# A change to a kernel

A Trainium2 kernel in raw Bass. Each change is traced through the code before it is run; then its result is given, and at the end why.

## The inputs

From the reference program:

~~~python
D_MODEL = 1024
BATCH = 1
SEQ = 512
DEPTH = 2
DEC_BATCH = 8
DEC_SEQ = 8
PAST_LEN = 512
PAGE_SIZE = 128
N_MIXERS = 2
N_FOX_LAYERS = (DEPTH + 1) // 2
N_MLSTM_LAYERS = DEPTH // 2
FOX_HEADS = 16
FOX_HEAD_DIM = D_MODEL // FOX_HEADS
FOX_Q_BLOCK = 128
FOX_IN = 3 * D_MODEL + FOX_HEADS
MLSTM_HEADS = 8
MLSTM_DV = D_MODEL // MLSTM_HEADS
MLSTM_DK = MLSTM_DV // 2
MLSTM_CHUNK = 64
MLSTM_IN = 2 * MLSTM_HEADS * MLSTM_DK + 2 * D_MODEL + 2 * MLSTM_HEADS
MOE_GROUPS = 4
MOE_EXPERTS_PER_GROUP = 8
MOE_EXPERTS = MOE_GROUPS * MOE_EXPERTS_PER_GROUP
MOE_TOP_K = 2
MOE_HIDDEN = 256
RMS_EPS = 1e-6
F32 = jnp.float32
kernel_name = 'hybrid_fox_mlstm_hmoe_step'
~~~

The reference program's inputs, by name, type and shape:

~~~text
x_prompt: float32 [1, 512, 1024]
x_sample: float32 [8, 8, 1024]
cache_k: float32 [1, 40, 128, 16, 64]
cache_v: float32 [1, 40, 128, 16, 64]
cache_logf: float32 [1, 40, 128, 16]
page_table: int32 [8, 4]
state_C: float32 [1, 8, 8, 64, 128]
state_n: float32 [1, 8, 8, 64]
state_m: float32 [1, 8, 8]
norm_mix: float32 [2, 1024]
norm_ffn: float32 [2, 1024]
norm_final: float32 [1024]
fox_w_in: float32 [1, 1024, 3088]
fox_b_f: float32 [1, 16]
fox_w_out: float32 [1, 1024, 1024]
mlstm_w_in: float32 [1, 1024, 3088]
mlstm_b_i: float32 [1, 8]
mlstm_b_f: float32 [1, 8]
mlstm_head_norm: float32 [1, 8, 128]
mlstm_w_out: float32 [1, 1024, 1024]
moe_w_group: float32 [2, 1024, 4]
moe_b_group: float32 [2, 4]
moe_w_router: float32 [2, 1024, 32]
moe_b_router: float32 [2, 32]
moe_w_gate: float32 [2, 32, 1024, 256]
moe_w_up: float32 [2, 32, 1024, 256]
moe_w_down: float32 [2, 32, 256, 1024]
~~~

## The kernel

This version passes the check below. Parts that the changes do not touch are left out, as marked.

~~~python
from contextlib import ExitStack
import numpy as np
import concourse.bass as bass
from concourse import mybir
F32 = mybir.dt.float32
I32 = mybir.dt.int32
U32 = mybir.dt.uint32
ALU = mybir.AluOpType
ACT = mybir.ActivationFunctionType
AX = mybir.AxisListType.X
P = 128
D = 1024
KC = D // P
PROMPT, SB, SS = 512, 8, 8
SAMP = SB * SS
NT = PROMPT // P + 1
TOK = PROMPT + SAMP
ROWS = [P] * (NT - 1) + [SAMP]
FH, FD = 16, 64
PAIRS = FH // 2
PAGE, NPAGE = 128, 4
PAST = PAGE * NPAGE
MH, MK, MV = 8, 64, 128
MPAIRS = MH // 2
# ... lines 25 to 48 left out
FOX_AT, FOX_W = {}, 0
# ... lines 50 to 79 left out
    def __init__(self, eng, sem, base=0):
        self.eng, self.sem, self.base, self.n = eng, sem, base, 0
# ... lines 82 to 89 left out
def trunk(nc, i, o):
    with ExitStack() as ctx:
        def lasting(name):
            return ctx.enter_context(nc.semaphore(name))
# ... lines 94 to 96 left out
        def sem(name):
            while len(taken) <= len(phases):
                taken.append([])
            taken[len(phases)].append(name)
            return sets[len(phases) % 2][len(taken[len(phases)]) - 1]
        def sb(name, shape, dt=F32, where=ctx):
            return where.enter_context(nc.sbuf_tensor(name, shape, dt))
        ps = ctx.enter_context(nc.psum_tensor("ps", [P, 8, 512], F32))
        psf = ps[:].rearrange("p b n -> p (b n)")
        ps2 = ps[:].rearrange("p (c b) n -> p c (b n)", b=2)
        h_dram = [nc.dram_tensor(f"h_rows{n}", (TOK, D), F32, kind="Internal").ap() for n in range(2)]
        y_dram = nc.dram_tensor("expert_rows", (2 * TOK, D), F32, kind="Internal").ap()
        negc_dram = nc.dram_tensor("negc_rows", (FH, PROMPT), F32, kind="Internal").ap()
# ... lines 110 to 112 left out
        x = sb("x", [P, NT, D])
        rows = sb("rows", [P, NT, D])
# ... lines 115 to 124 left out
        ident = const("ident")
        passed = lasting("passed")
        def alone(eng):
            eng.sem_inc(passed, 1)
        filled = lasting("filled")
        def fill_rows(sp):
# ... lines 131 to 136 stand in the diff
                pe.matmul(ps[:, bank, :], ident, const("ones")[:, 0:512], start=True, stop=True)
        def log_sigmoid_act(act, neg_abs, e, u, lnu, bent, rounded, logged):
# ... lines 139 to 154 left out
        def fox():
            dx = ExitStack()
            pages = sb("pages", [1, SB * NPAGE], I32, where=dx)
            arena = sb("fox_arena", [P, FOX_W], where=dx)
            def part(name, w=None):
                at, full = FOX_AT[name]
                return arena[:, at:at + (w or full)]
            qT = part("qT").rearrange("p (c t) -> p c t", c=PAIRS)
            kT = part("kT").rearrange("p (c t) -> p c t", c=PAIRS)
# ... lines 164 to 170 stand in the diff
            n = (t + 1) * P
            sp.dma_start(tri[:, (p + 1) % 2, :, TRI[t]:TRI[t] + n],
                         negc_dram[2 * p:2 * p + 2, 0:n].unsqueeze(0).broadcast_to([P, 2, n])).then_inc(landed, 16)
        def mask_rows(pool, tri, p, t, masked):
            own = tri[:, (p + 1) % 2, :, TRI[t] + t * P:TRI[t] + (t + 1) * P]
            pool.tensor_tensor(own, own, const("neg_causal").unsqueeze(1).broadcast_to([P, 2, P]), ALU.add).then_inc(masked, 1)
        def fox_project(pages, arena, qT, kT, v, tri):
# ... lines 178 to 181 left out
            negp = flat[0:FH, SB * (PAST + SS):SB * (PAST + SS) + PROMPT]
            knat = rows
            late = FOX_AT["kpg"][0]
            wblk = arena[:, late:late + 3 * KC * 512].rearrange("p (r c n) -> p r c n", r=3, c=KC)
            late += 3 * KC * 512
            z, neg_abs, e, u, lnu = (arena[0:FH, late + n * TOK:late + (n + 1) * TOK] for n in range(5))
            lf = lnu
            late += 5 * TOK
            lfs = arena[0:FH, late:late + 2 * (PAST + SS)].rearrange("p (u t) -> p u t", u=2)
            late += 2 * (PAST + SS)
            lf_nat = arena[:, late:late + NT * FH].rearrange("p (n h) -> p n h", h=FH)
            late += NT * FH
            lf_pages = arena[:, late:late + SB * NPAGE * FH].rearrange("p (n h) -> p n h", h=FH)
            late += SB * NPAGE * FH
            wf = arena[:, late:late + KC * FH].rearrange("p (c h) -> p c h", c=KC)
            late += KC * FH
            bf = arena[0:FH, late:late + 1]
            assert late < FOX_AT["tri"][0] + FOX_AT["tri"][1] // 2
# ... lines 200 to 203 left out
            w_in = [sem(f"fw_in{s}") for s in range(3)]
# ... lines 205 to 208 left out
            past_in, past_turned, past_kept = lasting("past_in"), sem("past_turned"), sem("past_kept")
# ... lines 210 to 215 left out
            def load_gain(eng, layer, k, landed):
                g = i["norm_ffn" if k else "norm_mix"]
                eng.dma_start(gains[:, 2 * layer + k, :], g[layer, :].rearrange("(p c) -> p c", c=KC)).then_inc(landed, 16)
            def load_block(sp, k):
                b = BLOCKS[k]
                sp.dma_start(wblk[:, k % 3], w_view[:, :, b * 512:b * 512 + 512]).then_inc(w_in[k % 3], 16)
            def sp_(sp):
                for n in range(L):
                    sp.dma_start(x[:, n, :], i["x_prompt"][0, n * P:(n + 1) * P, :]).then_inc(x_in[n], 16)
                sp.dma_start(x[0:SAMP, L, :], i["x_sample"].rearrange("b s d -> (b s) d")).then_inc(x_in[L], 16)
                sp.dma_start(wf, w_view[:, :, 3 * D:3 * D + FH]).then_inc(wf_in, 16)
# ... lines 227 to 276 left out
            def keys(pe, g):
                pe.wait_ge(w_in[g // 4], 16)
# ... lines 279 to 298 left out
            def pe_(pe):
# ... lines 300 to 314 left out
                for g in range(PAIRS):
# ... lines 316 to 321 left out
                    if g == 4:
                        pe.wait_ge(past_in, 16 * SB * NPAGE)
# ... lines 324 to 327 left out
                pe.wait_ge(k_kept, PAIRS)
                pe.wait_ge(past_kept, SB)
                for m in range(2 * L):
                    blk, n = divmod(m, L)
                    if n == 0:
                        pe.wait_ge(w_in[(2 + blk) % 3], 16 * (1 + blk))
# ... lines 334 to 349 left out
                for g in range(PAIRS):
                    pe.wait_ge(w_in[(4 + g // 4) % 3], 32)
# ... lines 352 to 361 left out
            def keep_values(eng, m):
                who = m % 2
                if m < 2 * L:
                    blk, n = divmod(m, L)
                    eng.wait_ge(v_done, m + 1)
                    dst, src = v[:, n, blk * 512:blk * 512 + 512], ps[:, m % 4, :]
                else:
                    blk = m - 2 * L
                    eng.wait_ge(v_done, 2 * L + 1)
                    dst, src = v[0:SAMP, L, blk * 512:blk * 512 + 512], ps[blk * SAMP:(blk + 1) * SAMP, blk, :]
                if who:
                    eng.tensor_copy(dst, src).then_inc(v_kept[1], 1)
                else:
                    eng.activation(dst, src, ACT.Copy).then_inc(v_kept[0], 1)
            def act_(act):
                act.dma_start(cst[:, 0:P], i["consts"][:, 0:P]).then_inc(ident_in, 16)
                load_gain(act, 0, 0, gain_in)
                act.dma_start(pages[:], i["page_table"].rearrange("(o b) n -> o (b n)", o=1)).then_inc(pages_in, 16)
# ... lines 380 to 395 left out
            def dve_(dve):
                dve.memset(sq[:], 1.0).then_inc(zeroed, 1)
                ch = Chain(dve, own)
                def mean(n):
                    dve.wait_ge(squared, n + 1)
                    dve.tensor_scalar(ms[:, n:n + 1], sq[:, n:n + 1], 1.0 / D, EPS, ALU.mult, ALU.add).then_inc(meaned, 1)
# ... lines 402 to 426 left out
                dve.tensor_tensor_scan(negp, const("ones", FH)[:, 0:PROMPT], lf[:, 0:PROMPT], 0.0,
# ... lines 428 to 431 left out
                for b in range(SB):
                    if b >= 2:
                        dve.wait_ge(negs_ready, b - 1)
                    ch.step(dve.tensor_copy(lfs[:, b % 2, PAST:], lf[:, PROMPT + b * SS:PROMPT + (b + 1) * SS]))
# ... lines 436 to 450 left out
                        keep_keys(n)
            phases.append(dict(sp=sp_, pool=pool_, pe=pe_, act=act_, dve=dve_))
# ... lines 453 to 459 stand in the diff
            tri = part("tri").rearrange("p (u h k) -> p u h k", u=2, h=2)
            spread = part("spread")
            sc = part("sc").rearrange("p (u k) -> p u k", u=6)
            flat = rows[:].rearrange("p n d -> p (n d)")
            pT = flat[:, 0:2 * QT_ * PROMPT].rearrange("p (h k q) -> p h k q", h=2, k=QT_)
            pa = ExitStack()
            negm = sb("pa_negmax", [P, 2 * STEPS], where=pa)
            rsum = sb("pa_sum", [P, 2 * STEPS], where=pa)
            rinv = sb("pa_inv", [P, 2 * STEPS], where=pa)
# ... lines 469 to 484 stand in the diff
            tri_in = [[sem(f"tri_in{u}_{t}") for t in range(QT_)] for u in range(2)]
            masked, s_done, m_done = sem("pa_masked"), sem("pa_s_done"), sem("pa_m_done")
            p_ready, t_done, t_kept = sem("pa_p_ready"), sem("pa_t_done"), [sem("pa_t_kept_a"), sem("pa_t_kept_v")]
# ... lines 488 to 494 stand in the diff
            dt_done, dt_kept, dts_kept, zero_d = sem("dt_done"), sem("dt_kept"), sem("dts_kept"), sem("d_zero")
            do_done, dinverted, do_kept, dot_done, dot_kept = (sem("do_done"), sem("d_inverted"), sem("do_kept"),
                                                               sem("dot_done"), sem("dot_kept"))
            PREP = 6
            def sp_(sp):
                def pair_rows(p):
                    for t in range(QT_):
                        if p >= 2:
                            sp.wait_ge(m_done, 2 * (QT_ * (p - 2) + t + 1))
                        tri_rows(sp, tri, p, t, tri_in[p % 2][t])
                def past_rows(b):
                    if b >= 2:
                        sp.wait_ge(dtopped, b - 1)
                    sp.dma_start(dbias[:, b % 2, 0:PAST], negs_dram[:, b, :].unsqueeze(1).broadcast_to([FH, SS, PAST])
                                 ).then_inc(db_in[b % 2], 16)
                pair_rows(1)
                sp.dma_start(negS, negs_new_dram.unsqueeze(1).broadcast_to([FH, SS, SB * SS])).then_inc(dec_in, 16)
                for p in range(2, PAIRS):
                    pair_rows(p)
                    if p - 2 < NPAGE:
# ... lines 515 to 530 stand in the diff
                        pool.wait_ge(tri_in[p % 2][t], 16 * ((p + 1) // 2))
                        mask_rows(pool, tri, p, t, masked)
                masks(1)
                for p in range(2, PAIRS):
                    masks(p)
                    if p - 2 < NPAGE:
                        load_page(pool, i["cache_v"], vpg[0], pages, 0, p - 2, v_in[0])
                pool.wait_ge(masked, QT_ * (PAIRS - 1))
                ch = Chain(pool, dec_own)
                ch(pool.memset(qbd, 0.0))
                for h in range(2):
                    r = slice(h * FD, (h + 1) * FD)
                    for j in range(2):
                        at = 16 * j + 8 * h
                        ch(pool.tensor_copy(qbd[r, :, j:PAIRS:2, at:at + SS].rearrange("d b g s -> d g b s"),
                                            qT[r, j:PAIRS:2, PROMPT:TOK].rearrange("d g (b s) -> d g b s", s=SS)))
# ... lines 547 to 552 stand in the diff
                    pool.tensor_tensor(dbias[:, b % 2, PAST:].rearrange("p (c s) -> p c s", s=SS),
                                       const("dec_mask")[:, b * SAMP:(b + 1) * SAMP].rearrange("p (c s) -> p c s", s=SS),
                                       negS[:, b * SS:(b + 1) * SS].unsqueeze(1).broadcast_to([P, SB, SS]), ALU.add
# ... lines 556 to 565 stand in the diff
                    pe.wait_ge(m_done, 2 * (s - 1))
                for h in range(2):
                    r = slice(h * FD, (h + 1) * FD)
                    mm = pe.matmul(ps[:, 2 * (s % 2) + h, 0:(t + 1) * P], qT[r, p, t * P:(t + 1) * P], kT[r, p, 0:(t + 1) * P],
                                   start=True, stop=True)
                mm.then_inc(s_done, 1)
            def turn_weights(pe, s):
                t = s % QT_
                for h in range(2):
# ... lines 575 to 577 left out
                    for k in range(t + 1):
                        mm = pe.transpose(ps[:, 4 + h, k * P:(k + 1) * P], sc[:, (2 * s + h) % 6, k * P:(k + 1) * P], ident)
                    mm.then_inc(t_done, 1)
            def values(pe, p):
                for h in range(2):
                    pe.wait_ge(t_kept[h], QT_ * (p + 1))
                if p:
                    pe.wait_ge(o_kept, p)
                for k in range(QT_):
                    for h in range(2):
                        mm = pe.matmul(ps[h * FD:(h + 1) * FD, 6, k * P:PROMPT], v[:, k, (2 * p + h) * FD:(2 * p + h + 1) * FD],
                                       pT[:, h, k, k * P:PROMPT], start=(k == 0), stop=(k == QT_ - 1))
                mm.then_inc(pv_done, 1)
                pe.wait_ge(inverted, p + 1)
                for t in range(QT_):
                    for h in range(2):
                        n = 2 * (QT_ * p + t) + h
                        mm = pe.matmul(ps[h * FD:(h + 1) * FD, 7, t * P:(t + 1) * P], rinv[:, n:n + 1].broadcast_to([P, FD]),
                                       ident, start=True, stop=True)
                mm.then_inc(rb_done, 1)
            def d_turn_keys(pe, b, pairs):
                for p in pairs:
                    n = PAIRS * b + p
# ... lines 601 to 607 stand in the diff
                if b:
                    pe.wait_ge(dot_kept, 2 * b)
                else:
                    pe.wait_ge(o_kept, PAIRS)
                for g in range(NPAGE):
                    pe.transpose(ps[:, 6, g * P:(g + 1) * P], pr[:, b % 2, g * P:(g + 1) * P], ident)
                pe.transpose(ps[0:SAMP, 7, 0:P], pr[:, b % 2, PAST:W], ident).then_inc(dt_done, 1)
# ... lines 615 to 626 stand in the diff
            def d_scores(pe, b):
                for u in range(2):
                    pe.wait_ge(kt_kept[u], 4 * b + 4)
                if b:
                    pe.wait_ge(dtopped, b)
                else:
                    pe.wait_ge(dec_own, PREP)
                    for h in range(2):
                        pe.wait_ge(t_kept[h], STEPS)
# ... lines 636 to 642 left out
            def d_turn_out(pe, b):
                pe.wait_ge(do_kept, b + 1)
                for t in range(2):
                    mm = pe.transpose(ps[:, 6, t * P:(1 + t) * P], d_o[:, t * P:(t + 1) * P], ident)
                mm.then_inc(dot_done, 1)
            def pe_(pe):
                scores(pe, 0)
# ... lines 650 to 663 stand in the diff
                    if b < SB:
                        d_turn_keys(pe, b, range(4, PAIRS))
# ... lines 666 to 671 left out
            def keep_turned(eng, s, h):
                p, t = divmod(s, QT_)
                eng.wait_ge(t_done, 2 * s + h + 1)
                if p and t == 0:
                    eng.wait_ge(pv_done, p)
                dst = pT[:, h, 0:t + 1, t * P:(t + 1) * P]
                src = ps[:, 4 + h, 0:(t + 1) * P].rearrange("p (k q) -> p k q", q=P)
                if h:
                    eng.tensor_copy(dst, src).then_inc(t_kept[1], 1)
                else:
                    eng.activation(dst, src, ACT.Copy).then_inc(t_kept[0], 1)
            def act_(act):
                def soft(s):
                    t = s % QT_
                    for h in range(2):
                        n = 2 * s + h
                        act.wait_ge(m_done, n + 1)
                        act.activation(sc[:, n % 6, 0:(t + 1) * P], sc[:, n % 6, 0:(t + 1) * P], ACT.Exp, bias=negm[:, n:n + 1],
                                       scale=-1.0, accum_out=rsum[:, n:n + 1]).then_inc(p_ready, 1)
                def keep_spread(p):
                    act.wait_ge(rb_done, p + 1)
                    if p:
                        act.wait_ge(o_kept, p)
                    act.activation(spread, ps[:, 7, :], ACT.Copy).then_inc(rb_kept, 1)
                for s in range(STEPS + 3):
                    if 2 <= s < STEPS + 2:
# ... lines 698 to 702 left out
                def d_keep_keys(b, p):
                    act.wait_ge(kt_done, PAIRS * b + p + 1)
                    if p == 0:
                        if b:
                            act.wait_ge(ds_done, b)
                        else:
                            act.wait_ge(pv_done, PAIRS)
                    act.activation(KT_[:, p, :], ps[:, p % 4, :], ACT.Copy).then_inc(kt_kept[0], 1)
                def d_soft(b):
                    act.wait_ge(dtopped, b + 1)
                    act.activation(pr[:, b % 2, :], pr[:, b % 2, :], ACT.Exp, bias=dnegtop[:, b:b + 1], scale=-1.0,
                                   accum_out=dtotal[:, b:b + 1]).then_inc(dp_ready, 1)
                def d_keep_weights(b):
                    act.wait_ge(dt_done, b + 1)
                    if b:
                        act.wait_ge(do_done, b)
# ... lines 719 to 732 left out
            def dve_(dve):
                def maximum(s):
# ... lines 735 to 738 left out
                    dve.wait_ge(s_done, s + 1)
                    for h in range(2):
# ... lines 741 to 743 left out
                        dve.tensor_tensor_reduce(sc[:, n % 6, 0:w], ps[:, 2 * (s % 2) + h, 0:w], tri[:, (p + 1) % 2, h, TRI[t]:TRI[t] + w],
                                                 -1.0, -NEG, ALU.add, ALU.min, negm[:, n:n + 1]).then_inc(m_done, 1)
# ... lines 746 to 749 left out
                def output(p):
                    dve.wait_ge(rb_kept, p + 1)
                    dve.tensor_tensor(turned[:, p, 0:PROMPT], ps[:, 6, :], spread, ALU.mult).then_inc(o_kept, 1)
                for s in range(STEPS + 3):
                    if 2 <= s < STEPS + 2:
# ... lines 755 to 757 left out
                    if s < STEPS:
# ... lines 759 to 761 left out
                dve.memset(prT[SAMP:P, NPAGE, :], 0.0).then_inc(zero_d, 1)
                dve.wait_ge(zero_d, 1)
                def d_keep_keys(b, p):
# ... lines 765 to 770 stand in the diff
                    dve.wait_ge(db_ready, b + 1)
                    dve.wait_ge(db_in[b % 2], 16 * (b // 2 + 1))
                    if b >= 2:
                        dve.wait_ge(dt_done, b - 1)
                    dve.tensor_tensor_reduce(pr[:, b % 2, :], psf[:, 4 * 512:4 * 512 + W], dbias[:, b % 2, :], -1.0, -NEG,
                                             ALU.add, ALU.min, dnegtop[:, b:b + 1]).then_inc(dtopped, 1)
# ... lines 777 to 779 left out
                def d_keep_new_weights(b):
                    dve.wait_ge(dt_done, b + 1)
                    if b:
                        dve.wait_ge(do_done, b)
                    dve.tensor_copy(prT[0:SAMP, NPAGE, :], ps[0:SAMP, 7, 0:P]).then_inc(dts_kept, 1)
                def d_keep_out(b):
                    dve.wait_ge(do_done, b + 1)
# ... lines 787 to 790 left out
                def d_place(b):
                    dve.wait_ge(dot_done, b + 1)
                    for h in range(2):
                        r = slice(h * FD, (h + 1) * FD)
                        src = ps[r, 6, SS * h:SS * h + SS]
                        src = bass.AP(src.tensor, src.offset, [src.ap[0], [32, 4], [P + 16, 2], [1, SS]])
                        dve.tensor_copy(turned[r, :, PROMPT + b * SS:PROMPT + (b + 1) * SS].rearrange("d (g t) q -> d g t q", t=2),
                                        src).then_inc(dot_kept, 1)
# ... lines 799 to 814 left out
                    if b < SB:
                        d_maximum(b)
                d_place(SB - 1)
            phases.append(dict(sp=sp_, pool=pool_, pe=pe_, act=act_, dve=dve_))
            pa.close()
        def out_and_experts(layer, w_dram):
            tag = f"moe{layer}_"
            mx = ExitStack()
            gain = gains[:, 2 * layer + 1, :]
            L = NT - 1
            SLOTS = 3
            gu = [sb(tag + f"gu{s}", [P, 2, 2, KC, HID], where=mx) for s in range(SLOTS)]
            wd = [sb(tag + f"wd{s}", [P, 2, 2, D], where=mx) for s in range(SLOTS - 1)]
            wd.append(rows[:, 0:4, :].rearrange("p (h m) d -> p h m d", h=2))
            w = gu[2][:].rearrange("p h k c n -> p (h k c n)").rearrange("p (c d) -> p c d", d=D)
            xT = rows[:, L, :].rearrange("p (c t) -> p c t", t=P)
            spare = turned[:].rearrange("p c t -> p (c t)")
            xg, y = (spare[:, k * D:(k + 2) * D].rearrange("p (s d) -> p s d", s=2) for k in (0, 2))
            sg, hid = spare[:, 4 * D:4 * D + HID], spare[:, 4 * D + HID:4 * D + 2 * HID]
            wr = sb(tag + "wr", [P, KC, SLOT], where=mx)
# ... lines 835 to 855 left out
            more_row = sb(tag + "more_row", [P, 2, MORE // 2], U32, where=mx)
            held = [gu[n // 4][:].rearrange("p h k c n -> p (h k c n)")[:, n % 4 * 2 * D:(n % 4 + 1) * 2 * D] for n in range(NT)]
# ... lines 858 to 864 stand in the diff
            cleared_, wr_in, lg_done, lT_kept, lg_turned = (sem(tag + "cleared"), sem(tag + "wr_in"), sem(tag + "lg_done"),
                                                            sem(tag + "lT_kept"), sem(tag + "lg_turned"))
            own, to_exp, exped = sem(tag + "own"), sem(tag + "to_exp"), sem(tag + "exped")
            both_ready, rank_done, sel_ready, src_done = sem(tag + "both"), sem(tag + "rank"), sem(tag + "sel"), sem(tag + "src")
# ... lines 869 to 871 left out
            x_in = [lasting(tag + f"x_in{u}") for u in range(2)]
            y_out = [lasting(tag + f"y_out{u}") for u in range(2)]
# ... lines 874 to 879 left out
            more_w, more_x = sem(tag + "more_w"), lasting(tag + "more_x")
            more_out = lasting(tag + "more_out")
# ... lines 882 to 884 left out
            def load_gate_up(sp, p):
                for half in range(2):
                    for k, name in enumerate(("moe_w_gate", "moe_w_up")):
                        sp.dma_start(gu[p % SLOTS][:, half, k],
                                     i[name][layer, 2 * p + half].rearrange("(p c) n -> p c n", c=KC)).then_inc(gu_in[p % SLOTS], 16)
            def load_gate_up_part(sp, p, u):
                cs = slice(u * KC // 2, (u + 1) * KC // 2)
                for half in range(2):
                    for k, name in enumerate(("moe_w_gate", "moe_w_up")):
                        sp.dma_start(gu[p % SLOTS][:, half, k, cs, :],
                                     i[name][layer, 2 * p + half].rearrange("(p c) n -> p c n", c=KC)[:, cs, :]).then_inc(fine_in[p][u], 16)
            def wait_gate_up(pe, p, c):
# ... lines 897 to 899 left out
                elif c == 0:
                    pe.wait_ge(gu_in[p % SLOTS], 64 * sum(q not in FINE for q in range(p % SLOTS, p + 1, SLOTS)))
            def load_down(sp, p):
                for half in range(2):
                    sp.dma_start(wd[p % SLOTS][:, half],
                                 i["moe_w_down"][layer, 2 * p + half].rearrange("(p c) n -> p c n", c=2)).then_inc(down_in[p % SLOTS], 16)
            def keep_row_tile(sp, n):
# ... lines 907 to 913 stand in the diff
                sp.dma_start(wr[:, :, GROUPS:LG], i["moe_w_router"][layer].rearrange("(p c) n -> p c n", c=KC)).then_inc(wr_in, 16)
                sp.dma_start(lb[0:GROUPS, :], i["moe_b_group"][layer:layer + 1, :].rearrange("a n -> n a"), allow_slow_non_contiguous=True).then_inc(wr_in, 16)
                sp.dma_start(lb[GROUPS:LG, :], i["moe_b_router"][layer:layer + 1, :].rearrange("a n -> n a"), allow_slow_non_contiguous=True).then_inc(wr_in, 16)
# ... lines 917 to 928 left out
                for p in range(SLOTS, STATIC + 1):
# ... lines 930 to 933 left out
                    elif p < STATIC:
# ... lines 935 to 940 left out
                with sp.If(live > 0):
                    for q in range(MORE // 2):
                        with sp.If(live > 2 * q):
                            sp.wait_ge(y_done, STATIC + q)
                            for half in range(2):
                                e = sp.value_load(ctl[0:1, 2 * q + half:2 * q + half + 1], min_val=0, max_val=EXP - 1)
                                for k, name in enumerate(("moe_w_gate", "moe_w_up")):
                                    sp.dma_start(gu[0][:, half, k], i[name][layer, bass.ds(e, 1)].rearrange("a (p c) n -> p (a c) n", c=KC)
# ... lines 949 to 952 left out
                for n in range(NT):
                    sp.dma_start(held[n][0:ROWS[n], :], y_dram[2 * n * P:2 * (n * P + ROWS[n]), :].rearrange("(p j) d -> p (j d)", j=2)
                                 ).then_inc(back_in[layer][n], 16)
            def rows_of(k, p):
                return row[:, k, p:p + 1] if p < STATIC else more_row[:, k, p - STATIC:p - STATIC + 1]
            def gather(pool, p, s, landed):
                pool.indirect_dma_start(xg[:, s, :], None, h_dram[layer], bass.IndirectOffsetOnAxis(ap=rows_of(0, p), axis=0),
# ... lines 960 to 965 left out
            def pool_(pool):
# ... lines 967 to 985 left out
                with pool.If(live > 0):
                    for q in range(MORE // 2):
                        with pool.If(live > 2 * q):
                            pool.wait_ge(xt_done, STATIC + q)
                            gather(pool, STATIC + q, 0, more_x)
                            scatter(pool, STATIC + q, 0, more_out)
# ... lines 992 to 998 stand in the diff
                        for half in range(2):
                            mm = pe.matmul(ps[:, 2 * n + half, :], turned[:, c, n * P:(n + 1) * P],
# ... lines 1001 to 1004 left out
                for c in range(KC):
                    for half in range(2):
                        mm = pe.matmul(ps[half * SAMP:(half + 1) * SAMP, half, :], turned[:, c, PROMPT:TOK],
                                       w[:, c, half * 512:half * 512 + 512], start=(c == 0), stop=(c == KC - 1))
                mm.then_inc(multiplied, 1)
            def flip(pe, n):
# ... lines 1011 to 1014 left out
                elif n < L:
# ... lines 1016 to 1018 left out
                for c in range(KC):
                    mm = pe.transpose(ps2[:, (1, 2, 1, 2, 0)[n], c * P:c * P + r], rows[0:r, n, c:D:KC], ident[0:r, 0:r])
# ... lines 1021 to 1189 left out
            def mean(dve, n):
                dve.wait_ge(squared, n + 1)
                dve.tensor_scalar(ms[:, n:n + 1], sq[:, n:n + 1], 1.0 / D, EPS, ALU.mult, ALU.add).then_inc(meaned, 1)
# ... lines 1193 to 1307 left out
                dve.wait_ge(y_done, p + 1)
                dve.tensor_copy(y[:, s, 512:1024], ps[:, 6, :]).then_inc(y_kept_v, 1)
# ... lines 1310 to 1315 stand in the diff
                        mean(dve, n - 1)
                mean(dve, L - 1)
# ... lines 1318 to 1347 left out
        def combine(dve, layer, n, combined):
            r = ROWS[n]
            dve.wait_ge(back_in[layer][n], 16)
# ... lines 1351 to 1355 left out
        def mlstm_project(qT, kT, knat, vaug, og, nat, carryb, C, qs, ws, tri01, negg_dram, small):
# ... lines 1357 to 1380 left out
            w_in = [sem(f"mw_in{s}") for s in range(3)]
            wg_in, hn_in, wg_zero = sem("mwg_in"), sem("mhn_in"), sem("mwg_zero")
            q_done, k_done, q_kept, k_kept = sem("mq_done"), sem("mk_done"), sem("mq_kept"), sem("mk_kept")
            v_done, v_kept, o_done, o_kept = sem("mv_done"), sem("mv_kept"), sem("mo_done"), sem("mo_kept")
# ... lines 1385 to 1392 left out
            def load_block(sp, k):
                b = BLOCKS[k]
                sp.dma_start(wblk[:, k % 3], w_view[:, :, b * 512:b * 512 + 512]).then_inc(w_in[k % 3], 16)
            def sp_(sp):
# ... lines 1397 to 1423 left out
                sp.dma_start(ws[R], negg_dram[:, PROMPT:TOK].unsqueeze(0).broadcast_to([SAMP, MH, SAMP])).then_inc(gs_in, 16)
# ... lines 1425 to 1469 left out
            def turn_gates(pe):
# ... lines 1471 to 1482 left out
                pe.transpose(ps[:, 7, 32:32 + SB * MPAIRS], nT, ident[0:SB * MPAIRS, 0:SB * MPAIRS]).then_inc(nat_done, 1)
# ... lines 1484 to 1491 left out
            def wide(pe, first, done, kept):
                for m in range(2 * L):
                    blk, n = divmod(m, L)
                    k = first + blk
                    if n == 0:
                        pe.wait_ge(w_in[k % 3], 16 * (k // 3 + 1))
# ... lines 1498 to 1526 left out
            def pe_(pe):
                idle_products(pe, 6, 5)
                for n, r in enumerate(ROWS):
# ... lines 1530 to 1541 left out
                    if n == 3:
                        pe.wait_ge(w_in[0], 16)
# ... lines 1544 to 1547 left out
                for g in range(1, 8):
                    k = g // 4
                    if g % 4 == 0:
                        pe.wait_ge(w_in[k], 16)
# ... lines 1552 to 1561 left out
            def act_(act):
# ... lines 1563 to 1584 left out
                for m in range(2 * L):
                    blk, n = divmod(m, L)
                    act.wait_ge(o_done, m + 1)
                    act.activation(og[:, n, blk * 512:blk * 512 + 512], ps[:, m % 4, :], ACT.Sigmoid).then_inc(o_kept, 1)
# ... lines 1589 to 1592 left out
                for blk in range(2):
                    act.activation(og[0:SAMP, L, blk * 512:blk * 512 + 512], ps[blk * SAMP:(blk + 1) * SAMP, 4 + blk, :], ACT.Sigmoid
                                   ).then_inc(o_kept, 1)
# ... lines 1596 to 1599 left out
            def dve_(dve):
                ch = Chain(dve, own)
                dve.memset(wg[:], 0.0).then_inc(wg_zero, 1)
                def mean(n):
                    dve.wait_ge(squared, n + 1)
                    dve.tensor_scalar(ms[:, n:n + 1], sq[:, n:n + 1], 1.0 / D, EPS, ALU.mult, ALU.add).then_inc(meaned, 1)
# ... lines 1606 to 1680 left out
                for k in range(2 * L):
                    blk, n = divmod(k, L)
                    dve.wait_ge(o_kept, k + 1)
                    part = og[:, n, blk * 512:blk * 512 + 512]
                    dve.tensor_tensor(part, part, hnorm[:, blk * 512:blk * 512 + 512], ALU.mult).then_inc(gated, 1)
# ... lines 1686 to 1691 left out
                for blk in range(2):
                    dve.wait_ge(o_kept, 2 * L + blk + 1)
                    part = og[0:SAMP, L, blk * 512:blk * 512 + 512]
                    dve.tensor_tensor(part, part, hnorm[0:SAMP, blk * 512:blk * 512 + 512], ALU.mult).then_inc(gated, 1)
                ch.wait()
            phases.append(dict(sp=sp_, pool=pool_, pe=pe_, act=act_, dve=dve_, clears="act"))
        def mlstm():
            mx = ExitStack()
            qT = sb("mqT", [P, MPAIRS, TOK], where=mx)
            kT = sb("mkT", [P, MPAIRS, TOK], where=mx)
# ... lines 1702 to 1717 left out
        def gate_rows_in(sp, tri, p, k, negg_dram, landed):
            n = PROMPT - k * P
            sp.dma_start(tri[:, :, LATER[k]:LATER[k] + n],
                         negg_dram[2 * p:2 * p + 2, k * P:PROMPT].unsqueeze(0).broadcast_to([P, 2, n])).then_inc(landed, 16)
# ... lines 1722 to 1724 left out
        def mlstm_cells(qT, kT, knat, vaug, og, nat, carryb, C, qs, ws, tri01, negg_dram):
# ... lines 1726 to 1731 left out
            tri = [tri01[:, 0], tri01[:, 1], tri23[:, 0], tri23[:, 1]]
# ... lines 1733 to 1745 left out
            s_done, e_ready, w_ready = sem("m2_s"), sem("m2_e"), sem("m2_w")
# ... lines 1747 to 1841 left out
            def score_steps(pe, p, step):
# ... lines 1843 to 1854 left out
                mm.then_inc(s_done, 1)
# ... lines 1856 to 1919 left out
            def pe_(pe):
# ... lines 1921 to 1939 left out
                pe.transpose(ps[0:NN, 7, 0:P], nn[:], ident).then_inc(nn_turned, 1)
# ... lines 1941 to 1971 left out
            def keep_flipped(act, p):
                act.wait_ge(f_done, p + 1)
                act.activation(turned[:, 2 * p:2 * p + 2, 0:PROMPT], ps[:, 2:4, :], ACT.Copy).then_inc(f_kept, 1)
# ... lines 1975 to 2001 left out
            def weigh(dve, p, step):
                bank, n = (0, 2, 0)[step], (512, 384, 384)[step]
                dve.wait_ge(s_done, 3 * p + step + 1)
# ... lines 2005 to 2081 left out
        def finish():
# ... lines 2083 to 2089 left out
            def sp_(sp):
                sp.dma_start(gl[:], i["norm_final"].rearrange("(a d) -> a d", a=1).broadcast_to([P, D])).then_inc(gl_in, 16)
# ... lines 2092 to 2104 left out
            def mean(dve, n):
                dve.wait_ge(squared, n + 1)
                dve.tensor_scalar(ms[:, n:n + 1], sq[:, n:n + 1], 1.0 / D, EPS, ALU.mult, ALU.add).then_inc(meaned, 1)
# ... lines 2108 to 2179 left out
~~~

## The check

Each version is built for the chip and then run in the instruction-level simulator with its race detector on. The run must end, and the outputs must be finite and agree with the reference within bounds. A version can fail by a data race, a semaphore race, a deadlock, NaN or inf, wrong values, a read of memory that it has not written, or a refusal by the build. The simulator fills memory that was never written with NaN and refuses most reads of bytes that still belong to an earlier tile.

## Change 1, to the kernel above

~~~diff
--- before.py
+++ after.py
@@ -131,6 +131,8 @@
             for row in range(0, 2 * TOK, P):
                 sp.dma_start(y_dram[row:row + P, :], x[:, 0, :]).then_inc(filled, 16)
         back_in = [[lasting(f"back_in{layer}_{n}") for n in range(NT)] for layer in range(2)]
+        w0_in, x_again = [lasting(f"w0_in{c}") for c in range(KC)], lasting("x_again")
+        W0_AT = 2 * 8 * D - SB * NPAGE
         back = []
         def idle_products(pe, count, bank):
             for _ in range(count):
@@ -164,7 +166,8 @@
             v = part("v").rearrange("p (n d) -> p n d", n=NT)
             tri = part("tri").rearrange("p (u h k) -> p u h k", u=2, h=2)
             fox_project(pages, arena, qT, kT, v, tri)
-            fox_attention(part, qT, kT, v, pages)
+            w0 = arena[:, W0_AT:W0_AT + KC * D].rearrange("p (c d) -> p c d", d=D)
+            fox_attention(part, qT, kT, v, pages, w0)
             dx.close()
             out_and_experts(0, i["fox_w_out"][0])
         def tri_rows(sp, tri, p, t, landed):
@@ -453,7 +456,7 @@
         def load_page(sp, cache, dst, pages, b, g, landed):
             page = sp.value_load(pages[0:1, NPAGE * b + g:NPAGE * b + g + 1], min_val=0, max_val=cache.shape[1] - 1)
             sp.dma_start(dst[:, g, :], cache[0, bass.ds(page, 1)].rearrange("a p h d -> p (a h d)")).then_inc(landed, 16)
-        def fox_attention(part, qT, kT, v, pages):
+        def fox_attention(part, qT, kT, v, pages, w0):
             QT_ = NT - 1
             STEPS = PAIRS * QT_
             W = PAST + SAMP
@@ -469,16 +472,17 @@
             dnegtop = sb("dnegtop", [P, SB], where=pa)
             dtotal = sb("dtotal", [P, SB], where=pa)
             drinv = sb("drinv", [P, SB], where=pa)
-            kpg = [part("kpg"), part("qT", NPAGE * D)]
-            vpg = [part("vpg"), part("kT", NPAGE * D)]
-            kpg = [t.rearrange("p (g n) -> p g n", g=NPAGE) for t in kpg]
-            vpg = [t.rearrange("p (g n) -> p g n", g=NPAGE) for t in vpg]
+            kpg = [part("kpg").rearrange("p (g n) -> p g n", g=NPAGE), x[:, 0:NPAGE, :],
+                   part("qT", NPAGE * D).rearrange("p (g n) -> p g n", g=NPAGE)]
+            vpg = [t.rearrange("p (g n) -> p g n", g=NPAGE)
+                   for t in (part("vpg"), part("kT", NPAGE * D), part("sc", NPAGE * D))]
+            RING = len(kpg)
             dbias = part("dbias").rearrange("p (u k) -> p u k", u=2)
             qbd = part("qbd").rearrange("p (b h c) -> p b h c", b=SB, h=PAIRS)
             kS = part("kS").rearrange("p (h t) -> p h t", h=PAIRS)
             negS = part("negS")
             KT_ = flat[:, 0:PAIRS * PAST].rearrange("p (c t) -> p c t", c=PAIRS)
-            later = part("tri")
+            later = part("tri")[:, 6 * PROMPT:]
             pr = later[:, 0:2 * W].rearrange("p (u k) -> p u k", u=2)
             prT = later[:, 2 * W:2 * W + (NPAGE + 1) * P].rearrange("p (g q) -> p g q", q=P)
             d_o = later[:, 2 * W + (NPAGE + 1) * P:2 * W + (NPAGE + 1) * P + 4 * FD]
@@ -488,7 +492,8 @@
             inverted, pv_done, rb_done, rb_kept, o_kept = (sem("pa_inverted"), sem("pa_pv_done"), sem("pa_rb_done"),
                                                             sem("pa_rb_kept"), sem("pa_o_kept"))
             dec_in, dec_own = sem("dec_in"), sem("dec_own")
-            k_in, v_in, db_in = [sem("dk_in0"), sem("dk_in1")], [lasting("dv_in0"), lasting("dv_in1")], [sem("db_in0"), sem("db_in1")]
+            k_in, v_in = [sem(f"dk_in{u}") for u in range(RING)], [lasting(f"dv_in{u}") for u in range(RING)]
+            db_in = [sem("db_in0"), sem("db_in1")]
             kt_done, kt_kept = sem("dkt_done"), [sem("dkt_kept_a"), sem("dkt_kept_v")]
             ds_done, dtopped, dp_ready = sem("ds_done"), sem("d_topped"), sem("dp_ready")
             db_ready = sem("db_ready")
@@ -515,16 +520,33 @@
                         load_page(sp, i["cache_k"], kpg[0], pages, 0, p - 2, k_in[0])
                     else:
                         past_rows(p - 2 - NPAGE)
-                for b in range(1, SB):
-                    if b == 1:
-                        sp.wait_ge(s_done, STEPS)
-                        sp.wait_ge(dec_own, PREP)
-                    else:
+                    if p >= PAIRS - NPAGE:
+                        load_page(sp, i["cache_k"], kpg[1], pages, 1, p - PAIRS + NPAGE, k_in[1])
+                def keys_in(b):
+                    for g in range(NPAGE):
+                        load_page(sp, i["cache_k"], kpg[b % RING], pages, b, g, k_in[b % RING])
+                sp.wait_ge(s_done, STEPS)
+                sp.wait_ge(dec_own, PREP)
+                keys_in(2)
+                for b in range(2, SB):
+                    if b + 1 < SB:
                         sp.wait_ge(kt_done, PAIRS * (b - 1))
-                    for g in range(NPAGE):
-                        load_page(sp, i["cache_k"], kpg[b % 2], pages, b, g, k_in[b % 2])
-                    if b >= 2:
-                        past_rows(b)
+                        keys_in(b + 1)
+                    past_rows(b)
+                def w_chunk(c):
+                    sp.dma_start(w0[:, c, :], i["fox_w_out"][0][c * P:(c + 1) * P, :]).then_inc(w0_in[c], 16)
+                sp.wait_ge(kt_done, PAIRS * (SB - 1))
+                w_chunk(0)
+                w_chunk(1)
+                sp.wait_ge(do_done, SB - 1)
+                for c in range(2, 6):
+                    w_chunk(c)
+                sp.wait_ge(dtopped, SB)
+                w_chunk(6)
+                w_chunk(7)
+                sp.wait_ge(kt_done, PAIRS * SB)
+                for n in range(NT - 1):
+                    sp.dma_start(x[:, n, :], i["x_prompt"][0, n * P:(n + 1) * P, :]).then_inc(x_again, 16)
             def pool_(pool):
                 def masks(p):
                     for t in range(QT_):
@@ -547,6 +569,9 @@
                 ch(pool.tensor_copy(kS, kT[:, :, PROMPT:TOK]))
                 assert ch.n == PREP
                 pool.wait_ge(dec_in, 16)
+                def values_in(b):
+                    for g in range(NPAGE):
+                        load_page(pool, i["cache_v"], vpg[b % RING], pages, b, g, v_in[b % RING])
                 for b in range(SB):
                     if b >= 2:
                         pool.wait_ge(dtopped, b - 1)
@@ -556,10 +581,12 @@
                                        ).then_inc(db_ready, 1)
                     if b == 1:
                         pool.wait_ge(s_done, STEPS)
-                    if b >= 2:
+                        values_in(1)
+                        pool.wait_ge(o_kept, PAIRS)
+                        values_in(2)
+                    if b >= 2 and b + 1 < SB:
                         pool.wait_ge(do_done, b - 1)
-                    for g in range(NPAGE if b else 0):
-                        load_page(pool, i["cache_v"], vpg[b % 2], pages, b, g, v_in[b % 2])
+                        values_in(b + 1)
             def scores(pe, s):
                 p, t = divmod(s, QT_)
                 if s >= 2:
@@ -601,7 +628,7 @@
                     if n >= 4:
                         pe.wait_ge(kt_kept[p % 2], (n - 4) // 2 + 1)
                     for g in range(NPAGE):
-                        mm = pe.transpose(ps[:, p % 4, g * P:(g + 1) * P], kpg[b % 2][:, g, p * P:(p + 1) * P], ident)
+                        mm = pe.transpose(ps[:, p % 4, g * P:(g + 1) * P], kpg[b % RING][:, g, p * P:(p + 1) * P], ident)
                     mm.then_inc(kt_done, 1)
             def d_turn_weights(pe, b):
                 pe.wait_ge(dp_ready, b + 1)
@@ -615,12 +642,12 @@
             def d_values(pe, b):
                 pe.wait_ge(dt_kept, b + 1)
                 pe.wait_ge(dts_kept, b + 1)
-                pe.wait_ge(v_in[b % 2], 64 * (b // 2 + 1))
+                pe.wait_ge(v_in[b % RING], 64 * (b // RING + 1))
                 if b:
                     pe.wait_ge(do_kept, b)
                 for k in range(NPAGE + 1):
                     for g in range(4):
-                        src = vpg[b % 2][:, k, :] if k < NPAGE else v[:, NT - 1, :]
+                        src = vpg[b % RING][:, k, :] if k < NPAGE else v[:, NT - 1, :]
                         mm = pe.matmul(ps[32 * g:32 * g + 32, 7, P:P + 4 * FD], prT[:, k, 32 * g:32 * g + 32],
                                        src[:, 4 * FD * g:4 * FD * (g + 1)], start=(k == 0), stop=(k == NPAGE))
                 mm.then_inc(do_done, 1)
@@ -650,14 +677,17 @@
                 for s in range(STEPS + 2):
                     if s + 1 < STEPS:
                         scores(pe, s + 1)
+                    if s == STEPS + 1:
+                        pe.wait_ge(m_done, 2 * STEPS)
+                        pe.wait_ge(k_in[0], 64)
+                        d_turn_keys(pe, 0, range(0, 4))
                     if s >= 5 and s % QT_ == 1:
                         values(pe, (s - 5) // QT_)
                     if 1 <= s <= STEPS:
                         turn_weights(pe, s - 1)
-                pe.wait_ge(m_done, 2 * STEPS)
                 for b in range(SB + 1):
-                    if b < SB:
-                        pe.wait_ge(k_in[b % 2], 64 * (b // 2 + 1))
+                    if 0 < b < SB:
+                        pe.wait_ge(k_in[b % RING], 64 * (b // RING + 1))
                         d_turn_keys(pe, b, range(0, 4))
                     if b:
                         d_turn_weights(pe, b - 1)
@@ -765,6 +795,8 @@
                     dve.wait_ge(kt_done, PAIRS * b + p + 1)
                     if b and p == 1:
                         dve.wait_ge(ds_done, b)
+                    elif p == 1:
+                        dve.wait_ge(pv_done, PAIRS)
                     dve.tensor_copy(KT_[:, p, :], ps[:, p % 4, :]).then_inc(kt_kept[1], 1)
                 def d_maximum(b):
                     dve.wait_ge(ds_done, b + 1)
@@ -858,7 +890,7 @@
             back.append(held)
             ef = sb(tag + "ef", [1, MORE + 1], where=mx)
             ctl = sb(tag + "ctl", [1, MORE + 1], I32, where=mx)
-            w_in = [sem(tag + f"w_in{c}") for c in range(KC)]
+            w_in = [sem(tag + f"w_in{c}") for c in range(KC)] if layer else w0_in
             multiplied, added = sem(tag + "multiplied"), sem(tag + "added")
             squared, meaned, rooted = sem(tag + "squared"), sem(tag + "meaned"), sem(tag + "rooted")
             scaled, flipped, gained, kept = sem(tag + "scaled"), sem(tag + "flipped"), sem(tag + "gained"), sem(tag + "kept")
@@ -907,7 +939,7 @@
                 sp.wait_ge(scaled, n + 1)
                 sp.dma_start(h_dram[layer][n * P:n * P + ROWS[n], :], rows[0:ROWS[n], n, :]).then_inc(kept, 16)
             def sp_(sp):
-                for c in range(KC):
+                for c in range(KC if layer else 0):
                     sp.dma_start(w[:, c, :], w_dram[c * P:(c + 1) * P, :]).then_inc(w_in[c], 16)
                 sp.wait_ge(cleared_, 2)
                 sp.dma_start(wr[:, :, 0:GROUPS], i["moe_w_group"][layer].rearrange("(p c) n -> p c n", c=KC)).then_inc(wr_in, 16)
@@ -992,7 +1024,8 @@
                             pool.wait_ge(more_out, 16 * q + 16)
                 pool.sem_inc(scattered, 1)
             def multiply_out(pe):
-                idle_products(pe, 4, 0)
+                if layer:
+                    idle_products(pe, 4, 0)
                 for c in range(KC):
                     pe.wait_ge(w_in[c], 16)
                     for n in range(L):
@@ -1310,6 +1343,8 @@
             def dve_(dve):
                 dve.memset(lT[:, TOK:], 0.0).then_inc(lT_kept, 1)
                 dve.memset(both[:, NT, :], 0.0).then_inc(both_ready, 1)
+                if layer == 0:
+                    dve.wait_ge(x_again, 16 * (NT - 1))
                 for n in range(L):
                     add_tile(dve, n)
                     if n:
~~~

### Trace

1. Hunks in order.
- New lasting semaphores `w0_in[0..7]` and `x_again`; `W0_AT = 2*8*D - SB*NPAGE` = 16384 − 32 = 16352.
- `w0` = arena columns 16352..24544, passed to `fox_attention`.
- `kpg` becomes three slots (`kpg`, `x[:, 0:4]`, `qT`), `vpg` three (`vpg`, `kT`, `sc`); `RING` = 3.
- `later` moves 3072 columns into `tri`, carrying `pr`, `prT`, `d_o`.
- `k_in`, `v_in` get three semaphores each.
- SP: batch 1 keys load in the pair loop; `keys_in` runs one batch ahead; eight `w_chunk` loads; `x` reloaded.
- Pool: `values_in` runs one batch ahead.
- PE: `% RING` indices; `d_turn_keys(pe, 0, range(0, 4))` moves into the step loop.
- DVE: `pv_done` wait for b = 0, p = 1.
- Layer 0 experts: `w_in = w0_in`, loads of `w` and `idle_products` dropped, `x_again` wait added.

2. Key ring. Does SP overwrite a slot that PE still reads? Batch 0 loads at p = 2..5 into slot 0 and batch 1 at p = 4..7 (pages 0..3) into `x[:, 0:4]`. Batch 2 goes into `qT` after `sp.wait_ge(s_done, STEPS)` and `sp.wait_ge(dec_own, PREP)`, which cover `scores` and the `qbd` copies. At b = 2, `kt_done >= 8` frees slot 0 for batch 3. At b = 4, 24 frees slot 2 for batch 5. At b = 6, 40 frees slot 1 (batch 4) for batch 7. PE waits `64 * (b // RING + 1)`: 64 for b = 1, 128 for b = 4, 192 for b = 7. A slot's next load is issued only after PE has passed the previous wait, so no other increments can meet it. The earlier readers of `x` sit in the previous phase; the phase join is left out.

3. Value ring. `values_in(1)` writes `kT` after `s_done >= STEPS`. The `kS` copy out of `kT` is on Pool's chain, and `PREP` counts it; the body of `Chain` is left out. `values_in(2)` writes `sc` columns 0..4096 after `o_kept >= PAIRS`. That value follows `rb_kept`, `rb_done`, `values(7)` and `t_kept >= 32`, so the last transposes out of `sc` are complete. With u = 6, `sc` may hold only 6 × 512 = 3072 columns; `part` slices the arena regardless of `full`, so up to 1024 columns may fall in the next part. The `FOX_AT` table is left out. At b = 2, `do_done >= 1` frees slot 0 for batch 3; at b = 6, `do_done >= 5` frees slot 1 for batch 7. The ring counts close.

4. Moved `later`. The start is 6 × 512 = 3072. `pr` takes 2 × 576 = 1152, `prT` 640 and `d_o` 256, ending at 5120. A triangular `tri` of 2 × 2 × (128+256+384+512) = 5120 columns holds this exactly, though `TRI` is not printed. The freed 3072 columns would take whatever part of the 1024 columns of step 3 falls in `tri`. The first writes, the `prT` memset and `d_maximum`, stay after the DVE step loop, as before.

5. Early key transposes. At s = 33 the new block writes banks 0..3 after `pe.wait_ge(m_done, 2 * STEPS)`, which covers DVE's last reads of the score banks. Then `values(pe, 7)` runs on banks 6 and 7, since (33 − 5) // 4 = 7. The hazard is `KT_`, which aliases `pT` in `flat`, now that `kt_done` rises before `values(7)` reads `pT`. ACT has `act.wait_ge(pv_done, PAIRS)` at p = 0, and DVE gains the same wait at p = 1; later copies follow on the same queues. Is there a cycle? `values(7)` needs `t_kept`, `o_kept >= 7` and `inverted >= 8`, all produced in step loops placed before `d_keep_keys`. The removed `m_done` wait reappears in the moved block, so nothing is lost.

6. Who writes `w` for layer 0? `multiply_out` reads `w`, a view of `gu[2]`, and no instruction writes `gu[2]` under that name before it. The design relies on `w0` having the same address. `pages` and `arena` start where `gu[0]` later starts, since `dx.close()` frees them. With `HID` = 256 each `gu` is 2·2·8·256 = 8192 columns, so `gu[2]` starts at column 16384, byte 65536. `W0_AT` assumes `pages` takes 32 words, 128 bytes, which gives 128 + 16352·4 = 65536. The addresses agree if no padding is added; the allocator is not printed.

7. Address agreement is not ownership. The bytes are written through `fox_arena`, a tensor closed before `moe0_gu2` is allocated. PE's first read of `w[:, 0, ...]` follows `pe.wait_ge(w_in[0], 16)`, so it is ordered, but it reads through `gu[2]` bytes whose last writer is the earlier tensor. The check states that the simulator refuses most reads of bytes that still belong to an earlier tile. In the passing code `sp.dma_start(w[:, c, :], ...)` wrote them under `gu[2]`; `range(KC if layer else 0)` removes that loop for layer 0. The first `load_gate_up` into slot 2 can only come after `multiply_out`, since it would destroy `w`. This read is met on every schedule that reaches the phase.

8. Do the `w0` writes race with earlier users of those columns? Chunks 0–1 (16352..18400) wait `kt_done >= 56`, which frees `kpg[0]` (batch 6). Chunks 2–5 (18400..22496) wait `do_done >= 7`, which frees `vpg[0]` (batch 6). Chunks 6–7 (22496..24544) wait `dtopped >= 8`, which follows the scores and frees `dbias`, `qbd` and `kS`. If `qT`, `kT` and `v` (4608 + 4608 + 5120 = 14336) come first, `kpg` ends at 18432, 32 columns into chunk 2, whose wait is later than all batch 6 key reads. `vpg` then ends at 22528, so chunk 6 covers its last 32 columns. SP passed `do_done >= 7` earlier in its own stream, which orders that too. The real layout is left out, so this is only consistent, not proven.

9. Reload of `x`. It waits `kt_done >= 64`, after batch 7's transposes out of slot 1. Four DMAs give `x_again` 64, and DVE waits `16 * (NT - 1)` = 64 before `add_tile`. Tile 4 of `x` is never overwritten. `x` is one lasting tensor, so name and bytes agree here.

10. Dropped `idle_products`. It carries no waits in its printed body, and it wrote only bank 0. The `start` flag of the first product loop is left out; the second loop uses `start=(c == 0)`. Semaphore demand grows by about ten, against the 256 per NeuronCore in the Trainium skill, "Trainium Architecture — The Big Picture", of which some are reserved; the total cannot be formed.

11. Weighing. The rings, waits and PSUM banks close on printed lines. An overlap race from steps 3 and 8 would come earlier, but it is only possible and rests on the unprinted layout. The read in step 7 is certain on the printed lines: layer 0's `multiply_out` reads `gu[2]` with no write under that tensor. The forecast is a refused read of memory that still holds the arena's data, at the first output-projection matmul of layer 0.

Verdict before the run: it reads memory that it has not written, or goes out of bounds (chance of passing: 27 in 100).

### Result

The version read memory that it had not written, or went out of bounds.

~~~text
RuntimeError: Attempt to read data for sbuf tensor moe0_gu2 (id: 27) accessed memory that's potentially conflicting with
  - fox_arena (line 103, 
~~~

## Why change 1 failed

Another version passed the same check. Against the failing version:

~~~diff
--- before.py
+++ after.py
@@ -169,7 +169,7 @@
             w0 = arena[:, W0_AT:W0_AT + KC * D].rearrange("p (c d) -> p c d", d=D)
             fox_attention(part, qT, kT, v, pages, w0)
             dx.close()
-            out_and_experts(0, i["fox_w_out"][0])
+            out_and_experts(0, i["fox_w_out"][0], w0)
         def tri_rows(sp, tri, p, t, landed):
             n = (t + 1) * P
             sp.dma_start(tri[:, (p + 1) % 2, :, TRI[t]:TRI[t] + n],
@@ -849,7 +849,7 @@
                 d_place(SB - 1)
             phases.append(dict(sp=sp_, pool=pool_, pe=pe_, act=act_, dve=dve_))
             pa.close()
-        def out_and_experts(layer, w_dram):
+        def out_and_experts(layer, w_dram, w_early=None):
             tag = f"moe{layer}_"
             mx = ExitStack()
             gain = gains[:, 2 * layer + 1, :]
@@ -858,7 +858,7 @@
             gu = [sb(tag + f"gu{s}", [P, 2, 2, KC, HID], where=mx) for s in range(SLOTS)]
             wd = [sb(tag + f"wd{s}", [P, 2, 2, D], where=mx) for s in range(SLOTS - 1)]
             wd.append(rows[:, 0:4, :].rearrange("p (h m) d -> p h m d", h=2))
-            w = gu[2][:].rearrange("p h k c n -> p (h k c n)").rearrange("p (c d) -> p c d", d=D)
+            w = w_early if w_early is not None else gu[2][:].rearrange("p h k c n -> p (h k c n)").rearrange("p (c d) -> p c d", d=D)
             xT = rows[:, L, :].rearrange("p (c t) -> p c t", t=P)
             spare = turned[:].rearrange("p c t -> p (c t)")
             xg, y = (spare[:, k * D:(k + 2) * D].rearrange("p (s d) -> p s d", s=2) for k in (0, 2))
~~~

The message names `moe0_gu2` as the tensor read and `fox_arena` as the conflicting one. `w_chunk` writes the output weights through `w0`, a view of the arena at `W0_AT` = 16384 − 32 = 16352. `dx.close()` frees the arena, and `gu[2]` is then allocated over bytes that include the arena's. `range(KC if layer else 0)` drops the loads that wrote `w` under `gu[2]` in the passing kernel. The failing read is therefore likely the first matmul of `multiply_out` on `w` after `pe.wait_ge(w_in[c], 16)`; the message prints no instruction. The deciding rule comes from the check and the message: most reads of bytes that still belong to an earlier tile are refused, this one among them.

The repair passes `w0` as `w_early`, and `w = w_early if w_early is not None else ...` makes layer 0 read through the tensor that wrote the bytes. This cures the read. The closed arena is now read while `gu[2]` owns that space, so later loads into `gu[2]` must still wait for the products; those waits are left out.

On a chip the read is ordered by `w0_in`, so only the checker objects if `w0` and `gu[2]` start at the same byte. The allocator is not printed, and a chip was not run.

The trace in hindsight. Step 7 decided it: `gu[2]` is read in layer 0 with no write under that tensor.

Step 6's address, 128 + 16352·4 = 65536, rested on the unprinted allocator; the message confirms an overlap with `fox_arena`, not an exact match. Steps 3, 4 and 8 rested on the left-out `FOX_AT` and `TRI` tables, step 2 on the phase join, step 10 on an unprinted `start` flag. The passing version keeps the rings, the moved `later`, the `w_chunk` waits and the dropped `idle_products` unchanged, so the possible overlap race of steps 3 and 8 did not show in the simulator; the chip is not run.

To carry over. When a change prefetches data into space that a later-allocated tensor will occupy and removes that tensor's own load, check that the first read goes through the same tensor that the prefetch wrote; equal addresses do not satisfy the simulator's ownership check.
